# A change to a kernel

A Trainium2 kernel in Tile. Each change is traced through the code before it is run; then its result is given, and at the end why.

## The inputs

From the reference program:

~~~python
D_MODEL = 1024
BATCH = 1
SEQ = 512
DEPTH = 1
MEM_LEN = 256
HEAD_DIM = 64
N_MIXERS = 4
MIX_W = 256
Q_BLOCK = 128
NSA_HEADS = 4
NSA_KV_HEADS = 2
NSA_GROUP = NSA_HEADS // NSA_KV_HEADS
CMP_LEN = 32
CMP_STRIDE = 16
CMP_HID = 256
SEL_BLOCK = 64
SEL_TOPK = 8
WINDOW = 512
FORCE_SCORE = 1e4
SB_HEADS = 4
RNN_W = 256
RNN_BLOCKS = 4
RNN_BW = RNN_W // RNN_BLOCKS
CONV_W = 4
LRU_C = 8.0
MLA_HEADS = 4
MLA_Q_RANK = 192
MLA_KV_RANK = 128
MLA_NOPE = 64
MLA_ROPE = 32
MLA_V = 64
ROPE_THETA = 10000.0
X_HEADS = 4
X_HEAD_DIM = 128
N_GROUPS = 4
EXPERTS_PER_GROUP = 8
N_EXPERTS = N_GROUPS * EXPERTS_PER_GROUP
TOPK_IN_GROUP = 2
D_EXPERT = 512
EXPERT_CHUNK = 256
DN_ALPHA = (2.0 * DEPTH) ** 0.25
DN_BETA = (8.0 * DEPTH) ** -0.25
LN_EPS = 1e-5
RMS_EPS = 1e-6
IN_OFFSETS = tuple(int(o) for o in np.concatenate([[0], np.cumsum(IN_SPLITS)[:-1]]))
N_IN = sum(IN_SPLITS)
kernel_name = 'hybrid_nsa_sb_rglru_mla_hmoe_deepnorm'
~~~

The reference program's inputs, by name, type and shape:

~~~text
x: float32 [1, 512, 1024]
mem: float32 [1, 256, 1024]
w_in: float32 [1, 1024, 6764]
nsa_cmp_pos: float32 [1, 2, 32, 64]
nsa_cmp_w1: float32 [1, 2, 2048, 256]
nsa_cmp_w2: float32 [1, 2, 256, 64]
rnn_conv_w: float32 [1, 4, 256]
rnn_conv_b: float32 [1, 256]
rnn_ga_w: float32 [1, 4, 64, 64]
rnn_ga_b: float32 [1, 256]
rnn_gx_w: float32 [1, 4, 64, 64]
rnn_gx_b: float32 [1, 256]
rnn_lambda: float32 [1, 256]
mla_q_norm: float32 [1, 192]
mla_kv_norm: float32 [1, 128]
mla_w_uq: float32 [1, 192, 384]
mla_w_ukv: float32 [1, 128, 512]
w_branch: float32 [1, 4, 256, 1024]
w_out: float32 [1, 1024, 1024]
ln1_g: float32 [1, 1024]
ln1_b: float32 [1, 1024]
x_wq: float32 [1, 1024, 512]
x_wkv: float32 [1, 1024, 1024]
x_wo: float32 [1, 512, 1024]
ln2_g: float32 [1, 1024]
ln2_b: float32 [1, 1024]
moe_rg_w: float32 [1, 1024, 4]
moe_rg_b: float32 [1, 4]
moe_re_w: float32 [1, 1024, 32]
moe_re_b: float32 [1, 32]
moe_w_gu: float32 [1, 32, 1024, 1024]
moe_w_down: float32 [1, 32, 512, 1024]
ln3_g: float32 [1, 1024]
ln3_b: float32 [1, 1024]
~~~

## The kernel

This version passes the check below. Parts that the changes do not touch are left out, as marked.

~~~python
from contextlib import ExitStack
import numpy as np
import concourse.bass as bass
import concourse.bacc as bacc
import concourse.tile as tile
from concourse import mybir
from concourse.bass_utils import run_bass_kernel_spmd
F32 = mybir.dt.float32
F32R = mybir.dt.float32r
BF16 = mybir.dt.bfloat16
I32 = mybir.dt.int32
U32 = mybir.dt.uint32
AF = mybir.ActivationFunctionType
ALU = mybir.AluOpType
AX = mybir.AxisListType
PSUM = bass.MemoryType.PSUM
S = 512
D = 1024
NT = 4
NK = 8
E = 32
ALPHA = 2.0 ** 0.25
NEG = -1.0e30
SLOT = 64
SHARED = ((0, 0), (0, 1))
RW = 40
RING = 9, 3, 8, 4, 3, 4
IN_BUFS = 23
S_BUFS = 8
SW = 520
BR_BUFS = 4
_W = (256, 128, 128, 128, 128, 128, 128, 12, 256, 256, 256, 256, 256, 192, 128, 32, 4096)
_O = np.concatenate([[0], np.cumsum(_W)[:-1]]).astype(int)
(O_AQ, O_AKC, O_AVC, O_AKS, O_AVS, O_AKW, O_AVW, O_AG, O_BQ, O_BK, O_BV, O_CX, O_CG, O_DCQ, O_DCKV,
 O_DKR, O_MG) = [int(o) for o in _O]
N_IN = int(sum(_W))
T_KC, T_VC, T_Q0, T_Q1, T_KS, T_KW, T_MIX, T_BQ0, T_BQ1, T_BK0, T_BK1, T_CKV, T_CQ, T_X0, T_X1, T_G0, T_G1 = range(17)
def _r(a, n):
    return np.arange(a, a + n)
_TILES = [
# ... lines 41 to 46 left out
_C_IDENT = 0
_C_ALIBI = 128
_C_CAUSAL = _C_ALIBI + 512
_C_SB1 = _C_CAUSAL + 512
_C_SB0 = _C_SB1 + 128
_C_END = _C_SB0 + 128
_C_CMP = _C_END
_C_ROPE = _C_CMP + 512
_C_PERM = _C_ROPE + 512
_C_ALL = _C_PERM + 128
_M_IOTA = 0
_M_IDX = 0
_M_GRP = 256
_M_END = _M_GRP + 32
_M_TRI = _M_END
_M_ALL = _M_TRI + 128
_P_CONVW = 0
_P_CONVB = 8
_P_GAB = 10
_P_GXB = 12
_P_LAM = 14
_P_QN = 16
_P_KVN = 18
_P_POS = 19
_P_W2 = 51
_P_END = _P_W2 + 256
# ... lines 73 to 104 left out
def _ktiles(w, n):
    k, c = w.shape
    return np.ascontiguousarray(w.reshape(k // 128, 128, c // n, n).transpose(2, 1, 0, 3))
# ... lines 108 to 138 left out
    dn = g["moe_w_down"][0].reshape(E, 2, 2, 128, 2, 512)
# ... lines 140 to 168 left out
def f32(ap):
    return ap.bitcast(F32)
class K:
    def __init__(self, tc, a, dbg=None):
        self.tc, self.nc, self.a, self.dbg = tc, tc.nc, a, dbg or {}
        self.n = 0
    def t(self, pool, shape, dt=F32, tag=None, bufs=None):
        self.n += 1
        kw = {} if bufs is None else {"bufs": bufs}
        return pool.tile(shape, dt, tag=tag, name=f"{tag}_{self.n}", **kw)
    def pool(self, st, name, bufs=1, **kw):
        return st.enter_context(self.tc.tile_pool(name=name, bufs=bufs, **kw))
    def dump(self, name, ap):
        if name in self.dbg:
            self.nc.sync.dma_start(self.dbg[name], ap)
    def raw(self, src, wp=None):
        t = self.t(wp or self.wp, [128, 1024], F32, "raw", 3)
        self.nc.sync.dma_start(t, src)
        return t
    def split(self, h, l, src):
        self.nc.scalar.activation(h, src, AF.Copy)
        self.nc.vector.tensor_tensor(l, src, f32(h), op=ALU.subtract)
    def wsplit(self, src, pool=False, r=None, wp=None):
        r = self.raw(src, wp) if r is None else r
        h = self.t(wp or self.wp, [128, 1024], F32R, "wh", 2 if wp is None else 3)
        l = self.t(wp or self.wp, [128, 1024], F32R, "wl", 2 if wp is None else 3)
        self.nc.scalar.activation(h, r, AF.Copy)
        (self.nc.gpsimd if pool else self.nc.vector).tensor_tensor(l, r, f32(h), op=ALU.subtract)
        return h, l
    def recip(self, t):
        for i in range(0, t.shape[1], 128):
            self.nc.vector.reciprocal(t[:, i:i + 128], t[:, i:i + 128])
    def mm(self, out, lhsT, rhs, start, stop):
        self.nc.tensor.matmul(out, lhsT, rhs, start=start, stop=stop, skip_group_check=True)
    def mm3(self, out, pairs, start=True, stop=True):
        n = len(pairs)
        for s in range(3):
            for i, (lh, ll, rh, rl) in enumerate(pairs):
                self.mm(out, ll if s == 2 else lh, rl if s == 1 else rh, start and s == 0 and i == 0,
                        stop and s == 2 and i == n - 1)
    def build(self):
        with ExitStack() as st:
            self.base = self.pool(st, "base")
            self.ident = self.t(self.base, [128, 128], F32, "ident")
            with ExitStack() as sw:
                self.wp = self.pool(sw, "wp")
                self.front()
                self.right = self.pool(st, "right", side="right")
                self.mid(st)
            self.moe(st)
# ... lines 219 to 269 left out
    def cc(self, o, n):
        return self.cst[:, o - 128:o - 128 + n]
    def pp(self, o, n=1):
        return self.prm[:, o:o + n]
# ... lines 274 to 278 left out
        def weight(i, half):
            r, h, l = [z[:, 512 * half:512 * half + 512] for z in w[i]]
            nc.sync.dma_start(r, a["winf"][(T_KC, T_VC)[i]][:, 512 * half:512 * half + 512])
            nc.scalar.activation(h, r, AF.Copy)
            (nc.gpsimd if i else nc.vector).tensor_tensor(l, r, f32(h), op=ALU.subtract)
        def column(k):
            r = self.t(self.ip, [128, 512], F32, "in", IN_BUFS)
            nc.sync.dma_start(r, a["xT"][k])
            self.split(self.XH[:, k, :], self.XL[:, k, :], r)
# ... lines 288 to 298 left out
    def first_proj(self, w):
        ps = [self.t(self.ps, [128, 512], F32, "mm", 3) for _ in range(2)]
        for i in range(2):
            for k in range(NK):
                _, h, l = [z[:, 128 * k:128 * k + 128] for z in w[i]]
                for s, (x, y) in enumerate(((h, self.XH), (h, self.XL), (l, self.XH))):
                    self.mm(ps[i], x, y[:, k, :], k == 0 and s == 0, k == NK - 1 and s == 2)
        return ps
    def proj(self, t, r=None):
        h, l = self.wsplit(self.a["winf"][t], r=r)
        ps = self.t(self.ps, [128, 512], F32, "mm", 3)
        self.mm3(ps, [(h[:, 128 * k:128 * k + 128], l[:, 128 * k:128 * k + 128], self.XH[:, k, :], self.XL[:, k, :])
                      for k in range(NK)])
        return ps
    def copy_out(self, ps, tag=None, bufs=None):
        t = self.t(self.ip, [128, 512], F32, tag, bufs) if tag else self.t(self.fp, [128, SW], F32, "S", S_BUFS)[:, :512]
        self.nc.scalar.activation(t, ps, AF.Copy)
        return t
    def stack_q(self, ps, scales=(1.0, 1.0)):
        nc = self.nc
        out = []
        for i in range(2):
            own, oth = slice(64 * i, 64 * i + 64), slice(64 - 64 * i, 128 - 64 * i)
            s = self.t(self.ip, [128, 512], F32R, "in", IN_BUFS)
            nc.scalar.activation(s[own], ps[own], AF.Copy, scale=scales[i])
            nc.vector.scalar_tensor_tensor(s[oth], ps[own], scales[i], f32(s[own]), op0=ALU.mult, op1=ALU.subtract)
            out.append(s)
        return out
# ... lines 327 to 339 left out
    def nsa_gates(self):
        nc = self.nc
        p = self.t(self.ps, [128, 512], F32, "t", 2)
        for q in range(NT):
            nc.tensor.transpose(p[:, 128 * q:128 * q + 128], self.tmix[:, 128 * q:128 * q + 128], self.ident)
        g = self.t(self.cp, [128, 4, 12], F32, "g12")
        nc.scalar.activation(g, p.rearrange("p (q c) -> p q c", c=128)[:, :, 96:108], AF.Tanh, scale=0.5)
        nc.vector.tensor_scalar(g, g, 0.5, 0.5, op0=ALU.mult, op1=ALU.add)
        self.g12 = g
    def values(self):
        acc = [self.t(self.ps, [128, 512], F32, "mm", 3) for _ in range(3)] + [self.t(self.ps, [128, 512], F32, "o", 1)]
# ... lines 351 to 361 left out
    def gelu2(self, x, n):
        nc = self.nc
        s = self.stile()[:, :n]
        nc.scalar.activation(s, x, AF.Square)
        nc.vector.tensor_scalar(s, s, 0.044715, 1.0, op0=ALU.mult, op1=ALU.add)
        nc.vector.tensor_tensor(s, s, x, op=ALU.mult)
        nc.scalar.activation(s, s, AF.Tanh, scale=float(np.sqrt(2.0 / np.pi)))
        nc.vector.scalar_tensor_tensor(s, s, 1.0, x, op0=ALU.add, op1=ALU.mult)
        return s
    def stile(self):
        return self.t(self.fp, [128, SW], F32, "S", S_BUFS)
# ... lines 373 to 375 left out
        for i, src in enumerate(srcs):
# ... lines 377 to 396 left out
    def compress_hidden(self, c):
        ph = self.chid
        r = [[], []]
        for j in range(2):
            for i in range(2):
                t = self.t(self.ip, [128, 512], F32, "in", IN_BUFS)
                self.nc.sync.dma_start(t, self.a["w1"][2 * c + i][:, 512 * j:512 * j + 512])
                r[i].append(t)
        for j in range(4):
            for i in range(2):
                self.mm(ph[64 * i:64 * i + 64, 0:256], self.cw[i][c // 2][:, 4 * (c % 2) + j].rearrange("p g c -> p (g c)"),
                        r[i][j // 2][:, 256 * (j % 2):256 * (j % 2) + 256], c == 0 and j == 0, c == 3 and j == 3)
# ... lines 409 to 415 left out
        pt = self.t(self.ps, [128, 512], F32, "t", 2)
        for k in range(2):
            nc.tensor.transpose(pt[:, 128 * k:128 * k + 128], hid[:, 128 * k:128 * k + 128], self.ident)
        hT = self.stile()[:, :256].rearrange("p (k c) -> p k c", c=128)
# ... lines 420 to 461 left out
        pt = self.t(self.ps, [128, 512], F32, "t", 2)
# ... lines 463 to 466 left out
    def transposed(self, ptiles):
# ... lines 468 to 483 left out
        return sorted(out, key=lambda z: z[0])
    def softmax(self, score, bias, scale, gate=None):
        nc, fp = self.nc, self.fp
        sm = self.t(fp, [128, 2, 4], F32, "sm", 4)
        tiles = []
# ... lines 489 to 505 left out
    def score64(self, qs, kh, kl):
        def f(q):
            n = max(256, 128 * (q + 1))
            ps = self.t(self.ps, [128, 512], F32, "s", 2)
            for i, k in enumerate((kh, kl)):
                self.mm(ps[:, :n], qs[:, 128 * q:128 * q + 128], k[:, :n], i == 0, i == 1)
            return ps
        return f
    def pv(self, o, half, pts, vcol, start, stop):
        for kt, p in pts:
            self.mm(o[64 * half:64 * half + 64, 128 * kt:512], self.v[kt][:, vcol:vcol + 64], p,
                    start and kt == 0, stop and kt == NT - 1)
    def branch(self, o):
        h = self.t(self.fp, [128, 512], F32R, "brh", BR_BUFS)
        l = self.t(self.fp, [128, 512], F32R, "brl", BR_BUFS)
        self.split(h, l, o)
        return h, l
# ... lines 523 to 536 left out
    def sb_proj(self):
        qs = self.stack_q(self.proj(T_BQ0)) + self.stack_q(self.proj(T_BQ1))
        ks = self.stack_k(self.proj(T_BK0)) + self.stack_k(self.proj(T_BK1))
        return qs, ks
# ... lines 541 to 571 left out
        nc, fp, ip, ps = self.nc, self.fp, self.ip, self.ps
# ... lines 573 to 658 left out
                def score(q, qh=qh, ql=ql, kh=khs[h], kl=kls[h]):
                    n = max(256, 128 * (q + 1))
                    sp = self.t(ps, [128, 512], F32, "s", 2)
                    tk = slice(128 * q, 128 * q + 128)
                    self.mm3(sp[:, :n], [(qh[0:96, tk], ql[0:96, tk], kh[0:96, :n], kl[0:96, :n])])
                    return sp
# ... lines 665 to 774 left out
    def mixed(self, mix):
        nc = self.nc
        self.XH = self.t(self.base, [128, 8, 512], F32R, "XH")
        self.XL = self.t(self.base, [128, 8, 512], F32R, "XL")
        for d in range(8):
            nc.scalar.activation(self.XH[:, d, :], mix[d], AF.Copy, scale=0.5)
            nc.vector.scalar_tensor_tensor(self.XL[:, d, :], mix[d], 0.5, f32(self.XH[:, d, :]), op0=ALU.mult, op1=ALU.subtract)
    def load_ln(self, pool, name, tag=None, bufs=None):
        src = self.a[name]
        out = []
        for i in range(2):
            t = self.t(pool, [128, 1024], F32, tag[i] if tag else f"ln{i}", bufs)
            self.nc.gpsimd.dma_start(t, bass.AP(tensor=src.tensor, offset=src.offset + 1024 * i, ap=[[0, 128], [1, 1024]]))
            out.append(t)
        return out
    def residual(self, stat, q, ch, p, scale):
        z = self.xt[q][:, 512 * ch:512 * ch + 512]
        self.nc.vector.scalar_tensor_tensor(z, z, scale, p, op0=ALU.mult, op1=ALU.add, accum_out=stat[:, ch:ch + 1])
    def norm_whole(self, z, stat, scr):
        nc = self.nc
        c = lambda i: stat[:, i:i + 1]
        nc.vector.tensor_scalar(c(2), c(0), c(1), -1.0 / D, op0=ALU.add, op1=ALU.mult)
        nc.scalar.activation(scr, z, AF.Square, bias=c(2), accum_out=c(3))
        nc.vector.tensor_scalar(c(4), c(3), 1.0 / D, 1e-5, op0=ALU.mult, op1=ALU.add)
        nc.gpsimd.tensor_tensor(c(5), c(4), self.mhalf, op=ALU.pow)
    def norm_square(self, stat, q, ch, scr):
        c = lambda i: stat[:, i:i + 1]
        if ch == 0:
            self.nc.vector.tensor_scalar(c(6), c(0), -2.0 / D, None, op0=ALU.mult)
        cs = slice(512 * ch, 512 * ch + 512)
        self.nc.scalar.activation(scr, self.xt[q][:, cs], AF.Square, bias=c(6), accum_out=c(3 + ch))
    def norm_stats(self, stat, n=1):
        nc = self.nc
        c = lambda i: stat[:, i * n:i * n + n]
        nc.vector.tensor_tensor(c(2), c(0), c(1), op=ALU.add)
        nc.vector.tensor_scalar(c(2), c(2), -1.0 / D, None, op0=ALU.mult)
        nc.vector.tensor_tensor(c(7), c(2), c(6), op=ALU.subtract)
        nc.vector.tensor_tensor(c(7), c(7), c(7), op=ALU.mult)
        nc.vector.tensor_scalar(c(7), c(7), -1.0, 1e-5, op0=ALU.mult, op1=ALU.add)
        nc.vector.tensor_tensor(c(3), c(3), c(4), op=ALU.add)
        nc.vector.scalar_tensor_tensor(c(3), c(3), 1.0 / D, c(7), op0=ALU.mult, op1=ALU.add)
        nc.vector.tensor_copy(c(7), c(2))
        nc.gpsimd.tensor_tensor(c(5), c(3), self.mhalf.to_broadcast([128, n]), op=ALU.pow)
        nc.gpsimd.tensor_tensor(c(6), c(2), c(5), op=ALU.mult)
    def norm_apply(self, z, stat, gb):
        nc = self.nc
        c = lambda i: stat[:, i:i + 1]
        for h in range(2):
            cs = slice(512 * h, 512 * h + 512)
            nc.vector.scalar_tensor_tensor(z[:, cs], z[:, cs], c(2), gb[0][:, cs], op0=ALU.add, op1=ALU.mult)
            nc.vector.scalar_tensor_tensor(z[:, cs], z[:, cs], c(5), gb[1][:, cs], op0=ALU.mult, op1=ALU.add)
    def restore(self, mp, ps):
        nc = self.nc
        self.xt = [self.t(self.right, [128, 1024], F32, f"xt{q}", 1) for q in range(NT)]
        for ch in range(2):
            gb = []
            for i in range(2):
                p = self.t(ps, [128, 512], F32, "acc", 4)
                for k in range(4):
                    r = NK * i + 4 * ch + k
                    self.mm(p[:, 128 * k:128 * k + 128], self.gbt[:, r:r + 1].to_broadcast([128, 128]), self.ident, True, True)
                gb.append(p)
            cs = slice(512 * ch, 512 * ch + 512)
            for q in range(NT):
                z = self.xt[q][:, cs]
                nc.gpsimd.tensor_tensor(z, f32(self.XH[:, q, cs]), f32(self.XL[:, q, cs]), op=ALU.add)
                nc.vector.tensor_tensor(z, z, gb[0], op=ALU.mult)
                nc.vector.tensor_tensor(z, z, gb[1], op=ALU.add)
    def mid(self, outer):
        nc, a = self.nc, self.a
        self.xt = []
        for q in range(NT):
            t = self.t(self.right, [128, 1024], F32, f"xt{q}")
            nc.gpsimd.dma_start(t, a["x"][128 * q:128 * q + 128])
            self.xt.append(t)
        self.mhalf = self.t(self.right, [128, 1], F32, "mhalf1")
        nc.gpsimd.memset(self.mhalf, -0.5)
        self.mc = self.t(self.right, [128, _M_END], F32, "mc")
        nc.gpsimd.dma_start(self.mc, a["mcst"][:, :_M_END])
        self.ops = self.pool(outer, "ops", space=PSUM)
        with ExitStack() as st:
# ... lines 856 to 861 left out
            ml = self.t(mw, [128, 8, 256], F32R, "ml")
            gb = self.load_ln(mg, "ln1")
            stat = [self.t(mq, [128, 8], F32, "stat", 8) for _ in range(NT)]
            XH, XL = self.XH, self.XL
            with ExitStack() as sw:
                pre = self.pool(sw, "pre", side="right")
                for ch in range(2):
# ... lines 869 to 901 left out
            TH = self.t(self.base, [128, 8, 512], F32R, "XH")
            TL = self.t(self.base, [128, 8, 512], F32R, "XL")
# ... lines 904 to 919 left out
            def project(f):
                h, l = self.wsplit(a["wq"][f])
                p = self.t(ps, [128, 512], F32, "acc", 4)
                self.mm3(p, [(h[:, 128 * k:128 * k + 128], l[:, 128 * k:128 * k + 128], TH[:, k, :], TL[:, k, :])
                             for k in range(NK)])
                qh = self.t(mp, [128, 512], F32R, "qh", 3)
                ql = self.t(mp, [128, 512], F32R, "ql", 3)
                self.split(qh, ql, p)
                qs.append((qh, ql))
# ... lines 929 to 994 left out
            for q in range(NT):
                tk = slice(128 * q, 128 * q + 128)
                zT = self.t(self.wp, [128, 1024], F32, "raw", 3).rearrange("p (k c) -> p k c", c=128)
                for ch in range(2):
                    cs = slice(512 * ch, 512 * ch + 512)
                    p = self.t(ps, [128, 512], F32, "acc", 4)
                    self.mm3(p, [(oh[:, k, tk], ol[:, k, tk], wo[k][0][:, cs], wo[k][1][:, cs]) for k in range(4)])
                    with self.tc.high_priority():
                        self.residual(stat[q], q, ch, p, ALPHA)
                        self.norm_square(stat[q], q, ch, self.t(mq, [128, 1024], BF16, "sq")[:, :512])
                        p = self.t(ps, [128, 512], F32, "t", 2)
                        for k in range(4):
                            kk = 4 * ch + k
                            nc.tensor.transpose(p[:, 128 * k:128 * k + 128], self.xt[q][:, 128 * kk:128 * kk + 128], self.ident)
                        nc.scalar.activation(zT[:, 4 * ch:4 * ch + 4, :], p.rearrange("p (k c) -> p k c", c=128), AF.Copy)
                with self.tc.high_priority():
                    self.norm_stats(stat[q])
                    pl = self.t(ps, [128, 512], F32, "s" if q < NT - 1 else "t", 2)
                    for k in range(NK):
                        self.mm(pl[:RW, :128], rw[:, k, :], zT[:, k, :], k == 0, k == NK - 1)
                    lt = self.t(mq, [128, 128], F32, "lt", 2)
                    nc.vector.tensor_copy(lt[:RW], pl[:RW, :128])
                    nc.tensor.transpose(pl[:, 128:128 + RW], lt[:RW], self.ident[:RW, :RW])
                    self.route(mq, q, pl[:, 128:128 + RW], pl[:, 256:256 + E], rb, stat[q])
                z = self.xt[q]
                nc.scalar.activation(z, z, AF.Identity, scale=stat[q][:, 5:6], bias=stat[q][:, 6:7])
                nc.scalar.activation(self.XH[:, q, :], z, AF.Copy)
                for ch in range(2):
                    cs = slice(512 * ch, 512 * ch + 512)
                    (nc.vector if q == NT - 1 and ch else nc.gpsimd).tensor_tensor(self.XL[:, q, cs], z[:, cs], f32(self.XH[:, q, cs]), op=ALU.subtract)
    def route_init(self, mq, tri):
        rp = self.right
        self.tri = self.t(rp, [128, 256], BF16, "tri")
        self.nc.gpsimd.dma_start(tri, self.a["mcst"][:, _M_TRI:_M_ALL])
        self.nc.vector.tensor_copy(self.tri[:, 0:128], tri)
        self.nc.vector.memset(self.tri[:, 128:256], 1.0)
        self.ones = tri
        self.nc.vector.memset(tri, 1.0)
        self.asg = [self.t(rp, [128, E], BF16, f"asg{q}") for q in range(NT)]
        self.cum = [self.t(rp, [128, E], BF16, f"cum{q}") for q in range(NT)]
        self.rk = [self.t(rp, [128, 2], F32, f"rk{q}") for q in range(NT)]
        self.sids = self.t(rp, [128, 2 * NT], F32, "sids")
        self.sid = [self.sids[:, 2 * q:2 * q + 2] for q in range(NT)]
        self.w = self.t(rp, [128, 4, 2], F32, "w")
        self.lg4 = self.t(rp, [128, 4, RW], F32, "lg4")
        self.mx4 = self.t(rp, [128, 4, 2, 8], F32, "mx4")
        self.eidx = [self.t(rp, [128, 2], F32, f"eidx{q}") for q in range(NT)]
        self.cnt = self.t(rp, [128, 1], I32, "cnti")
    def router_weights(self, mid, mp, ps, rw, rb, gbt):
        nc = self.nc
        bw = self.t(mid, [128, 512], F32, "PT", 4)[:, :8 * RW].rearrange("p (k c) -> p k c", c=RW)
        sw = self.t(mp, [128, 2, RW], F32, "sw")
        nc.vector.tensor_tensor(bw, rw, gbt[:, 8:16].unsqueeze(2).to_broadcast([128, 8, RW]), op=ALU.mult)
        nc.vector.tensor_tensor(rw, rw, gbt[:, 0:8].unsqueeze(2).to_broadcast([128, 8, RW]), op=ALU.mult)
        for i, w in enumerate((rw, bw)):
            nc.vector.tensor_reduce(sw[:, i], w.rearrange("p k c -> p c k"), axis=AX.X, op=ALU.add)
        p = self.t(ps, [128, 512], F32, "s", 2)
        self.mm(p[:, :2 * RW], self.ones, sw.rearrange("p a c -> p (a c)"), True, True)
        nc.vector.tensor_copy(rb[:, 0], p[:, 0:RW])
        nc.vector.tensor_tensor(rb[:, 1], rb[:, 1], p[:, RW:2 * RW], op=ALU.add)
    def route(self, mp, q, logits, pr, rb, stat):
        nc = self.nc
        io = self.mc[:, _M_IOTA:_M_IOTA + E]
# ... lines 1058 to 1079 left out
        rk, sid = self.rk[q], self.sid[q]
# ... lines 1081 to 1083 left out
        nc.vector.scalar_tensor_tensor(sid, ei, float(SLOT), rk, op0=ALU.mult, op1=ALU.add)
# ... lines 1085 to 1090 left out
    def route_weights(self, mp, ps):
        nc = self.nc
        gl, mx, w = self.lg4[:, :, 0:4], self.mx4, self.w
        sc = self.t(mp, [128, 3, 4], F32, "wsc")
        c = lambda i: sc[:, i].unsqueeze(2)
        p = self.t(ps, [128, 512], F32, "s", 2)
        self.mm(p[:, 0:E], self.tri[:, 128:256], self.cum[NT - 1], True, True)
        nc.vector.tensor_reduce(sc[:, 0, 0:1], p[:, 0:E], axis=AX.X, op=ALU.max)
        nc.vector.tensor_copy(self.cnt, sc[:, 0, 0:1])
        nc.vector.tensor_tensor(gl, gl, mx[:, :, 0, 0:1].to_broadcast([128, 4, 4]), op=ALU.subtract)
        nc.scalar.activation(gl, gl, AF.Exp)
        nc.vector.tensor_tensor(c(0), mx[:, :, 1, 1:2], mx[:, :, 1, 0:1], op=ALU.subtract)
        nc.scalar.activation(c(0), c(0), AF.Exp)
        nc.vector.tensor_reduce(sc[:, 1], gl, axis=AX.X, op=ALU.add)
        nc.vector.scalar_tensor_tensor(c(2), c(0), 1.0, c(1), op0=ALU.add, op1=ALU.mult)
        nc.vector.reciprocal(w[:, :, 0:1], c(2))
        nc.vector.tensor_tensor(w[:, :, 1:2], w[:, :, 0:1], c(0), op=ALU.mult)
    def onehots(self, rel, n):
        nc = self.nc
        oh = [self.t(self.m0, [128, 256], F32R, f"oh{q}")[:, :n] for q in range(NT)]
        io = self.mc[:, _M_IOTA:_M_IOTA + n]
        for q in range(NT):
            t = self.t(self.m0, [128, 256], F32, "wt", 3)[:, :n]
            nc.vector.tensor_scalar(t, io, rel[q][:, 0:1], None, op0=ALU.is_equal)
            nc.vector.scalar_tensor_tensor(oh[q], io, rel[q][:, 1:2], t, op0=ALU.is_equal, op1=ALU.add)
        return oh
    def weigh(self, rel, n):
        nc = self.nc
        io = self.mc[:, _M_IOTA:_M_IOTA + n]
        wo = [self.t(self.m0, [128, 256], F32, f"oh{q}")[:, :n] for q in range(NT)]
        for q in range(NT):
            t = [self.t(self.m0, [128, 256], F32, "wt", 3)[:, :n] for _ in range(2)]
            for j in range(2):
                nc.vector.tensor_scalar(t[j], io, rel[q][:, j:j + 1], self.w[:, q, j:j + 1], op0=ALU.is_equal, op1=ALU.mult)
            nc.vector.tensor_tensor(wo[q], t[0], t[1], op=ALU.add)
        return wo
    def gather(self, ps, oh, n, dst, first=False):
        blocks = [self.t(ps, [128, 2, 256], F32, "acc", 4) for _ in range(4)] if first else None
        order = [(q, b) for q in range(NT) for b in range(4)] if first else [(q, b) for b in range(4) for q in range(NT)]
        p = None
        for q, b in order:
            if first:
                p = blocks[b]
            elif q == 0:
                p = self.t(ps, [128, 2, 256], F32, "s", 2)
            for i in range(2):
                d = 2 * b + i
                for j, xs in enumerate((self.XH, self.XL)):
                    self.mm(p[:, i, :n], xs[:, q, 128 * d:128 * d + 128], oh[q], q == 0 and i == 0 and j == 0, q == NT - 1 and j == 1)
            if q == NT - 1:
                for k, t in enumerate(dst):
                    w = t.shape[2]
                    for d in (2 * b, 2 * b + 1):
                        self.nc.scalar.activation(t[:, d, :], p[:, d - 2 * b, w * k:w * k + w], AF.Identity,
                                                  scale=self.gbt[:, d:d + 1], bias=self.gbt[:, NK + d:NK + d + 1])
    def slots(self, mp, ps, wo, cols):
        nc = self.nc
        n = cols.stop - cols.start
        pt = self.t(ps, [128, 512], F32, "s", 2)
        for q in range(NT):
            nc.tensor.transpose(pt[:n, 128 * q:128 * q + 128], wo[q][:, cols], self.ident)
        ohT = self.t(mp, [128, 512], F32R, "ohT", 2)
        ws = self.t(mp, [128, 1], F32, "ws", 3)
        nc.scalar.activation(ohT[:n], pt[:n], AF.Copy, accum_out=ws[:n])
        nc.vector.tensor_scalar(ohT[:n], pt[:n], 0.0, None, op0=ALU.not_equal)
        return ohT, ws
    def combine(self, ps, rows, ohT, yh, yl, last=None, scale=1.0):
        n = 0
        for ch in range(2):
            cs = slice(512 * ch, 512 * ch + 512)
            for q in range(NT):
                p = self.t(ps, [128, 512], F32, "acc", 4) if last is not None and n % 3 else self.t(ps, [128, 512], F32, "s", 2)
                n += 1
                self.mm(p, ohT[:rows, 128 * q:128 * q + 128], yh[:rows, cs], True, False)
                self.mm(p, ohT[:rows, 128 * q:128 * q + 128], yl[:rows, cs], False, True)
                z = self.xt[q][:, cs]
                if last is None:
                    self.nc.vector.scalar_tensor_tensor(z, z, scale, p, op0=ALU.mult, op1=ALU.add)
                else:
                    self.residual(last[0][q], q, ch, p, 1.0)
                    last[1](q, ch)
    def halves(self, mp):
        t = self.t(mp, [128, 1024], F32, "hh", 1)
        return t[:, :512], t[:, 512:]
    def chunk(self, src):
        self.cn += 1
        if self.cn - 1 in self.once:
            pool, tag = self.once[self.cn - 1]
            t = self.t(pool, [128, 1024], F32, tag, 1)
            self.nc.sync.dma_start(t, src)
            return t
        i = self.ci % sum(RING)
        self.ci += 1
        for pool, n in zip(self.rings, RING):
            if i < n:
                break
            i -= n
        t = self.t(pool, [128, 1024], F32, "ring", n)
        self.nc.sync.dma_start(t, src)
        return t
    def load_pair(self, p):
        a = self.a
        gu = [[], []]
        dn = [[], []]
        for k in range(NK):
            for i in range(2):
                gu[i].append(self.chunk(a["gu"][2 * p + i, k]))
        for k in range(4):
            for i in range(2):
                dn[i].append(self.chunk(a["dn"][2 * p + i, k]))
        return gu, dn
    def hidden(self, ps, xg, gu, tag):
        pg = [self.t(ps, [128, 512], F32, tag, 4 if tag == "acc" else 2) for _ in range(2)]
        for k in range(NK):
            for ch in range(2):
                for i in (1, 0):
                    self.mm(pg[ch][64 * i:64 * i + 64], xg[:, k, 64 * i:64 * i + 64],
                            gu[i][k][:, 512 * ch:512 * ch + 512], k == 0, k == NK - 1)
        return pg
    def down(self, mp, ps, pg, ws, dn, last=False):
        nc = self.nc
        h, hT = self.halves(mp)
        with self.tc.high_priority():
            nc.scalar.activation(h, pg[0], AF.Silu)
            nc.vector.tensor_tensor(h, h, pg[1], op=ALU.mult)
            pt = self.t(ps, [128, 512], F32, "s", 2)
            for k in range(4):
                nc.tensor.transpose(pt[:, 128 * k:128 * k + 128], h[:, 128 * k:128 * k + 128], self.ident)
            nc.scalar.activation(hT, pt, AF.Copy)
        py = [self.t(ps, [128, 512], F32, "t", 2) for _ in range(2)]
        for ch in range(2):
            for k in range(4):
                for i in (1, 0):
                    self.mm(py[ch][64 * i:64 * i + 64], hT[:, 128 * k + 64 * i:128 * k + 64 * i + 64],
                            dn[i][2 * ch + k // 2][:, 512 * (k % 2):512 * (k % 2) + 512], k == 0, k == 3)
        yh = self.t(self.m2, [128, 1024], F32R, "yh", 1)
        yl = self.t(self.m2, [128, 1024], F32R, "yl", 1)
        for ch in range(2):
            cs = slice(512 * ch, 512 * ch + 512)
            if last:
                nc.vector.tensor_scalar(yh[:, cs], py[ch], ws, None, op0=ALU.mult)
            else:
                nc.scalar.activation(yh[:, cs], py[ch], AF.Copy, scale=ws)
            nc.vector.scalar_tensor_tensor(yl[:, cs], py[ch], ws, f32(yh[:, cs]), op0=ALU.mult, op1=ALU.subtract)
        return yh, yl
    def overflow(self, m1, mp, ps):
        nc, tc, a = self.nc, self.tc, self.a
        most = nc.values_load(self.cnt[0:1, 0:1], min_val=0, max_val=S)
        with tc.If(most > SLOT):
            off = self.t(mp, [128, 1], F32, "off")
            eid = self.t(mp, [128, 1], F32, "eid")
            nc.vector.memset(off, 0.0)
            with tc.For_i(SLOT, most, SLOT):
                nc.vector.tensor_scalar(off, off, float(SLOT), None, op0=ALU.add)
                nc.vector.memset(eid, 0.0)
                with tc.For_i(0, E, 1) as e:
                    self.overflow_expert(m1, mp, ps, off, eid, a["gu"][bass.ds(e, 1)], a["dn"][bass.ds(e, 1)])
                    nc.vector.tensor_scalar(eid, eid, 1.0, None, op0=ALU.add)
    def overflow_expert(self, m1, mp, ps, off, eid, gu, dn):
# ... lines 1250 to 1256 left out
        xg = self.t(mp, [128, 8, 128], F32, "xg", 2)[:, :, :SLOT]
        self.gather(ps, oh, SLOT, [xg])
        wo = self.weigh(rel, SLOT)
        ohT, ws = self.slots(m1, ps, wo, slice(0, SLOT))
        def stream(src, n, parts):
            for c in range(n):
                w = self.t(self.m2, [128, 1024], F32, ("yh", "yl")[c % 2], 1)
                nc.sync.dma_start(w, src[0, c])
                for i in range(2):
                    out, lhs, start, stop = parts(c, i)
                    self.mm(out[:SLOT], lhs, w[:, 512 * i:512 * i + 512], start, stop)
        pg = [self.t(ps, [128, 512], F32, "acc", 4) for _ in range(2)]
        stream(gu, NK, lambda c, i: (pg[i], xg[:, c, :], c == 0, c == NK - 1))
        h, hT = self.halves(mp)
        nc.scalar.activation(h[:SLOT], pg[0][:SLOT], AF.Silu)
        nc.vector.tensor_tensor(h[:SLOT], h[:SLOT], pg[1][:SLOT], op=ALU.mult)
        pt = self.t(ps, [128, 512], F32, "s", 2)
        for k in range(4):
            nc.tensor.transpose(pt[:, SLOT * k:SLOT * k + SLOT], h[:SLOT, 128 * k:128 * k + 128], self.ident[:SLOT, :SLOT])
        nc.scalar.activation(hT[:, :4 * SLOT], pt[:, :4 * SLOT], AF.Copy)
        py = [self.t(ps, [128, 512], F32, "t", 2) for _ in range(2)]
        stream(dn, 4, lambda c, i: (py[c // 2], hT[:, SLOT * (2 * (c % 2) + i):SLOT * (2 * (c % 2) + i) + SLOT],
                                    c % 2 + i == 0, c % 2 + i == 2))
        yh = self.t(self.m2, [128, 1024], F32R, "yh", 1)
        yl = self.t(self.m2, [128, 1024], F32R, "yl", 1)
        for ch in range(2):
            cs = slice(512 * ch, 512 * ch + 512)
            nc.scalar.activation(yh[:SLOT, cs], py[ch][:SLOT], AF.Copy, scale=ws[:SLOT])
            nc.vector.scalar_tensor_tensor(yl[:SLOT, cs], py[ch][:SLOT], ws[:SLOT], f32(yh[:SLOT, cs]), op0=ALU.mult, op1=ALU.subtract)
        self.combine(ps, SLOT, ohT, yh, yl)
    def moe(self, st):
        nc, ps = self.nc, self.ops
        self.ci = 0
        pool = lambda name: self.pool(st, name, reuse_waits="tile")
        rings = [pool(f"ring{c}") for c in "FEC"]
        self.m0 = pool("moe0")
        rings.append(pool("ringD"))
        self.m2 = pool("moe2")
        mp = m1 = pool("moe1")
        self.rings = [self.ringA, pool("ringB")] + rings[2:] + [rings[1], rings[0]]
        self.once = {13: (self.m2, "yh"), 14: (self.m2, "yl"), 15: (mp, "hh")}
        self.once.update({16 + q: (self.right, f"xt{q}") for q in range(NT)})
        self.cn = 0
        n = E // 2
        def prep(qd):
            if qd:
                nc.vector.tensor_scalar(self.sids, self.sids, -256.0, None, op0=ALU.add)
            oh = self.onehots(self.sid, 256)
            xg = [self.t(mp, [128, 8, 128], F32, "xg", 2) for _ in range(2)]
            self.gather(ps, oh, 256, xg, qd == 0)
            return xg
        def slots(b):
            return self.slots(m1, ps, wo, slice(128 * b, 128 * b + 128))
        wts = {0: self.load_pair(0)}
        xgs = prep(0)
        done = None
        for p in range(n):
            if p + 1 < n:
                wts[p + 1] = self.load_pair(p + 1)
            gu, dn = wts.pop(p)
            if done is not None:
                self.combine(ps, 128, *done, scale=ALPHA if p == 1 else 1.0)
            if p == n // 2 - 1:
                self.overflow(m1, mp, ps)
            pg = self.hidden(ps, xgs[p % 2], gu, "acc" if p else "t")
            if p == 0:
                self.route_weights(m1, ps)
                for q in range(NT):
                    self.dump(f"sid{q}", self.sid[q])
                    self.dump(f"wt{q}", self.w[:, q])
                wo = self.weigh(self.sid, 256)
                ohT, ws = slots(0)
            if p % 2 == 0:
                following = slots(1)
            elif p + 1 < n:
                xgs = prep((p + 1) // 2)
                wo = self.weigh(self.sid, 256)
                following = slots(0)
            done = (ohT, *self.down(mp, ps, pg, ws, dn, p == n - 1))
            if p == 0:
                self.restore(m1, ps)
                for q in range(NT):
                    self.dump(f"x2_{q}", self.xt[q])
            ohT, ws = following
        gb = self.load_ln(mp, "ln3", ("xg", "xg"), 2)
        sums = self.t(mp, [128, 32], F32, "stat")
        stat = [sums.rearrange("p (i q) -> p q i", q=NT)[:, q] for q in range(NT)]
        def finish(q, ch):
            self.norm_square(stat[q], q, ch, self.t(mp, [128, 2048], BF16, "hh", 1)[:, :512])
            if ch == 0:
                return
            if q == NT - 1:
                self.norm_stats(sums, NT)
                for h in range(2):
                    for q in range(NT):
                        output(q, h)
        def output(q, h):
            cs = slice(512 * h, 512 * h + 512)
            z, g, b = self.xt[q][:, cs], gb[0][:, cs], gb[1][:, cs]
            mean, rstd, shift = [stat[q][:, i:i + 1] for i in (7, 5, 6)]
            if (h, q) in SHARED:
                nc.scalar.activation(z, z, AF.Identity, scale=rstd, bias=shift)
                nc.gpsimd.tensor_tensor(z, z, g, op=ALU.mult)
                nc.gpsimd.tensor_tensor(z, z, b, op=ALU.add)
            else:
                nc.vector.scalar_tensor_tensor(z, z, mean, g, op0=ALU.add, op1=ALU.mult)
                nc.vector.scalar_tensor_tensor(z, z, rstd, b, op0=ALU.mult, op1=ALU.add)
            nc.sync.dma_start(self.a["out"][128 * q:128 * q + 128, cs], z)
        self.combine(ps, 128, *done, (stat, finish))
_IN = ("cst", "mcst", "x", "xT", "winf", "wv", "wing", "wbr", "wout", "wq", "wk", "wxv", "memT", "wxo", "ln1", "ln2", "ln3",
       "rw", "rb", "gbt", "gu", "dn", "w1", "prm", "wsm")
def kernel(**inputs):
    arrays = _prep(inputs)
    nc = bacc.Bacc("TRN2", target_bir_lowering=False, num_devices=1)
    a = {n: nc.dram_tensor(n, arrays[n].shape, F32, kind="ExternalInput").ap() for n in _IN}
    a["out"] = nc.dram_tensor("out", (S, D), F32, kind="ExternalOutput").ap()
    with tile.TileContext(nc, schedule_with_timeline_sim=True) as tc:
        K(tc, a).build()
    r = run_bass_kernel_spmd(nc, [arrays], core_ids=[0])
    return r.results[0]["out"].reshape(1, S, D)
~~~

## The check

Each version is built for the chip and then run in the instruction-level simulator with its race detector on. The run must end, and the outputs must be finite and agree with the reference within bounds. A version can fail by a data race, a semaphore race, a deadlock, NaN or inf, wrong values, a read of memory that it has not written, or a refusal by the build. The simulator fills memory that was never written with NaN and refuses most reads of bytes that still belong to an earlier tile. Tile gives a tile its slot at its first write; tiles of one tag take their slots in the order in which the code first writes them, while other ready work may be reordered; a deadlock over slots is found when the kernel is built.

## Change 1, to the kernel above

~~~diff
--- before.py
+++ after.py
@@ -823,23 +823,25 @@
             cs = slice(512 * h, 512 * h + 512)
             nc.vector.scalar_tensor_tensor(z[:, cs], z[:, cs], c(2), gb[0][:, cs], op0=ALU.add, op1=ALU.mult)
             nc.vector.scalar_tensor_tensor(z[:, cs], z[:, cs], c(5), gb[1][:, cs], op0=ALU.mult, op1=ALU.add)
-    def restore(self, mp, ps):
+    def gains(self, ps, ch):
+        out = []
+        for i in range(2):
+            p = self.t(ps, [128, 512], F32, "acc", 4)
+            for k in range(4):
+                r = NK * i + 4 * ch + k
+                self.mm(p[:, 128 * k:128 * k + 128], self.gbt[:, r:r + 1].to_broadcast([128, 128]), self.ident, True, True)
+            out.append(p)
+        return out
+    def restore(self, gb):
         nc = self.nc
         self.xt = [self.t(self.right, [128, 1024], F32, f"xt{q}", 1) for q in range(NT)]
         for ch in range(2):
-            gb = []
-            for i in range(2):
-                p = self.t(ps, [128, 512], F32, "acc", 4)
-                for k in range(4):
-                    r = NK * i + 4 * ch + k
-                    self.mm(p[:, 128 * k:128 * k + 128], self.gbt[:, r:r + 1].to_broadcast([128, 128]), self.ident, True, True)
-                gb.append(p)
             cs = slice(512 * ch, 512 * ch + 512)
             for q in range(NT):
                 z = self.xt[q][:, cs]
-                nc.gpsimd.tensor_tensor(z, f32(self.XH[:, q, cs]), f32(self.XL[:, q, cs]), op=ALU.add)
-                nc.vector.tensor_tensor(z, z, gb[0], op=ALU.mult)
-                nc.vector.tensor_tensor(z, z, gb[1], op=ALU.add)
+                (nc.gpsimd if q < 2 else nc.vector).tensor_tensor(z, f32(self.XH[:, q, cs]), f32(self.XL[:, q, cs]), op=ALU.add)
+                nc.vector.tensor_tensor(z, z, gb[ch][0], op=ALU.mult)
+                nc.vector.tensor_tensor(z, z, gb[ch][1], op=ALU.add)
     def mid(self, outer):
         nc, a = self.nc, self.a
         self.xt = []
@@ -1021,7 +1023,7 @@
                 nc.scalar.activation(self.XH[:, q, :], z, AF.Copy)
                 for ch in range(2):
                     cs = slice(512 * ch, 512 * ch + 512)
-                    (nc.vector if q == NT - 1 and ch else nc.gpsimd).tensor_tensor(self.XL[:, q, cs], z[:, cs], f32(self.XH[:, q, cs]), op=ALU.subtract)
+                    nc.gpsimd.tensor_tensor(self.XL[:, q, cs], z[:, cs], f32(self.XH[:, q, cs]), op=ALU.subtract)
     def route_init(self, mq, tri):
         rp = self.right
         self.tri = self.t(rp, [128, 256], BF16, "tri")
@@ -1155,30 +1157,24 @@
         nc.vector.tensor_scalar(ohT[:n], pt[:n], 0.0, None, op0=ALU.not_equal)
         return ohT, ws
     def combine(self, ps, rows, ohT, yh, yl, last=None, scale=1.0):
-        n = 0
-        for ch in range(2):
+        def step(ch, q, p):
             cs = slice(512 * ch, 512 * ch + 512)
-            for q in range(NT):
-                p = self.t(ps, [128, 512], F32, "acc", 4) if last is not None and n % 3 else self.t(ps, [128, 512], F32, "s", 2)
-                n += 1
-                self.mm(p, ohT[:rows, 128 * q:128 * q + 128], yh[:rows, cs], True, False)
-                self.mm(p, ohT[:rows, 128 * q:128 * q + 128], yl[:rows, cs], False, True)
-                z = self.xt[q][:, cs]
-                if last is None:
-                    self.nc.vector.scalar_tensor_tensor(z, z, scale, p, op0=ALU.mult, op1=ALU.add)
-                else:
-                    self.residual(last[0][q], q, ch, p, 1.0)
-                    last[1](q, ch)
+            self.mm(p, ohT[:rows, 128 * q:128 * q + 128], yh[:rows, cs], True, False)
+            self.mm(p, ohT[:rows, 128 * q:128 * q + 128], yl[:rows, cs], False, True)
+            z = self.xt[q][:, cs]
+            if last is None:
+                self.nc.vector.scalar_tensor_tensor(z, z, scale, p, op0=ALU.mult, op1=ALU.add)
+            else:
+                self.residual(last[0][q], q, ch, p, 1.0)
+                last[1](q, ch)
+        for i in range(2 * NT):
+            p = self.t(ps, [128, 512], F32, "acc", 4) if last is not None and i % 3 else self.t(ps, [128, 512], F32, "s", 2)
+            step(i // NT, i % NT, p)
+            yield
     def halves(self, mp):
         t = self.t(mp, [128, 1024], F32, "hh", 1)
         return t[:, :512], t[:, 512:]
     def chunk(self, src):
-        self.cn += 1
-        if self.cn - 1 in self.once:
-            pool, tag = self.once[self.cn - 1]
-            t = self.t(pool, [128, 1024], F32, tag, 1)
-            self.nc.sync.dma_start(t, src)
-            return t
         i = self.ci % sum(RING)
         self.ci += 1
         for pool, n in zip(self.rings, RING):
@@ -1188,6 +1184,26 @@
         t = self.t(pool, [128, 1024], F32, "ring", n)
         self.nc.sync.dma_start(t, src)
         return t
+    def load_first(self):
+        a = self.a
+        src = []
+        for p in range(2):
+            src += [a["gu"][2 * p + i, k] for k in range(NK) for i in range(2)]
+            src += [a["dn"][2 * p + i, k] for k in range(4) for i in range(2)]
+        ring = [j for j in range(len(src)) if j not in self.once]
+        got = {}
+        for j in ring[:20] + [16, 17, 13, 14, 18] + ring[20:31] + [19, 15] + ring[31:]:
+            if j in self.once:
+                pool, tag = self.once[j]
+                got[j] = self.t(pool, [128, 1024], F32, tag, 1)
+                self.nc.sync.dma_start(got[j], src[j])
+            else:
+                got[j] = self.chunk(src[j])
+        w = {}
+        for p in range(2):
+            c = [got[24 * p + j] for j in range(24)]
+            w[p] = [c[0:16:2], c[1:16:2]], [c[16::2], c[17::2]]
+        return w
     def load_pair(self, p):
         a = self.a
         gu = [[], []]
@@ -1199,24 +1215,26 @@
             for i in range(2):
                 dn[i].append(self.chunk(a["dn"][2 * p + i, k]))
         return gu, dn
-    def hidden(self, ps, xg, gu, tag):
-        pg = [self.t(ps, [128, 512], F32, tag, 4 if tag == "acc" else 2) for _ in range(2)]
-        for k in range(NK):
-            for ch in range(2):
-                for i in (1, 0):
-                    self.mm(pg[ch][64 * i:64 * i + 64], xg[:, k, 64 * i:64 * i + 64],
-                            gu[i][k][:, 512 * ch:512 * ch + 512], k == 0, k == NK - 1)
-        return pg
-    def down(self, mp, ps, pg, ws, dn, last=False):
+    def hidden(self, pg, xg, gu, k):
+        for ch in range(2):
+            for i in (1, 0):
+                self.mm(pg[ch][64 * i:64 * i + 64], xg[:, k, 64 * i:64 * i + 64],
+                        gu[i][k][:, 512 * ch:512 * ch + 512], k == 0, k == NK - 1)
+    def activate(self, mp, ps, pg, fill):
         nc = self.nc
         h, hT = self.halves(mp)
         with self.tc.high_priority():
             nc.scalar.activation(h, pg[0], AF.Silu)
             nc.vector.tensor_tensor(h, h, pg[1], op=ALU.mult)
-            pt = self.t(ps, [128, 512], F32, "s", 2)
+        fill()
+        pt = self.t(ps, [128, 512], F32, "s", 2)
+        with self.tc.high_priority():
             for k in range(4):
                 nc.tensor.transpose(pt[:, 128 * k:128 * k + 128], h[:, 128 * k:128 * k + 128], self.ident)
             nc.scalar.activation(hT, pt, AF.Copy)
+        return hT
+    def down(self, ps, hT, ws, dn, last=False):
+        nc = self.nc
         py = [self.t(ps, [128, 512], F32, "t", 2) for _ in range(2)]
         for ch in range(2):
             for k in range(4):
@@ -1283,7 +1301,8 @@
             cs = slice(512 * ch, 512 * ch + 512)
             nc.scalar.activation(yh[:SLOT, cs], py[ch][:SLOT], AF.Copy, scale=ws[:SLOT])
             nc.vector.scalar_tensor_tensor(yl[:SLOT, cs], py[ch][:SLOT], ws[:SLOT], f32(yh[:SLOT, cs]), op0=ALU.mult, op1=ALU.subtract)
-        self.combine(ps, SLOT, ohT, yh, yl)
+        for _ in self.combine(ps, SLOT, ohT, yh, yl):
+            pass
     def moe(self, st):
         nc, ps = self.nc, self.ops
         self.ci = 0
@@ -1296,7 +1315,6 @@
         self.rings = [self.ringA, pool("ringB")] + rings[2:] + [rings[1], rings[0]]
         self.once = {13: (self.m2, "yh"), 14: (self.m2, "yl"), 15: (mp, "hh")}
         self.once.update({16 + q: (self.right, f"xt{q}") for q in range(NT)})
-        self.cn = 0
         n = E // 2
         def prep(qd):
             if qd:
@@ -1307,37 +1325,47 @@
             return xg
         def slots(b):
             return self.slots(m1, ps, wo, slice(128 * b, 128 * b + 128))
-        wts = {0: self.load_pair(0)}
+        engines = self.tc.manual_schedule(engines={nc.tensor.engine, nc.sync.engine})
+        engines.__enter__()
+        wts = self.load_first()
         xgs = prep(0)
         done = None
         for p in range(n):
-            if p + 1 < n:
+            work = iter(()) if done is None else self.combine(ps, 128, *done, scale=ALPHA if p == 1 else 1.0)
+            if p == n // 2 - 1:
+                ohT, ws = slots(p % 2)
+                for _ in work:
+                    pass
+                self.overflow(m1, mp, ps)
+            if 0 < p < n - 1:
                 wts[p + 1] = self.load_pair(p + 1)
             gu, dn = wts.pop(p)
-            if done is not None:
-                self.combine(ps, 128, *done, scale=ALPHA if p == 1 else 1.0)
-            if p == n // 2 - 1:
-                self.overflow(m1, mp, ps)
-            pg = self.hidden(ps, xgs[p % 2], gu, "acc" if p else "t")
+            pg = [self.t(ps, [128, 512], F32, "acc" if p else "t", 4 if p else 2) for _ in range(2)]
+            for k in range(NK):
+                self.hidden(pg, xgs[p % 2], gu, k)
+                if p and k == 3 and p != n // 2 - 1:
+                    ohT, ws = slots(p % 2)
+                if k >= (2 if p != 1 else 5):
+                    next(work, None)
+            gb = []
+            def fill():
+                if p == 0:
+                    gb.append(self.gains(ps, 0))
+                for _ in work:
+                    pass
+            hT = self.activate(mp, ps, pg, fill)
             if p == 0:
+                gb.append(self.gains(ps, 1))
                 self.route_weights(m1, ps)
-                for q in range(NT):
-                    self.dump(f"sid{q}", self.sid[q])
-                    self.dump(f"wt{q}", self.w[:, q])
                 wo = self.weigh(self.sid, 256)
                 ohT, ws = slots(0)
-            if p % 2 == 0:
-                following = slots(1)
-            elif p + 1 < n:
+            if p % 2 and p + 1 < n:
                 xgs = prep((p + 1) // 2)
                 wo = self.weigh(self.sid, 256)
-                following = slots(0)
-            done = (ohT, *self.down(mp, ps, pg, ws, dn, p == n - 1))
+            done = (ohT, *self.down(ps, hT, ws, dn, p == n - 1))
             if p == 0:
-                self.restore(m1, ps)
-                for q in range(NT):
-                    self.dump(f"x2_{q}", self.xt[q])
-            ohT, ws = following
+                self.restore(gb)
+        engines.__exit__(None, None, None)
         gb = self.load_ln(mp, "ln3", ("xg", "xg"), 2)
         sums = self.t(mp, [128, 32], F32, "stat")
         stat = [sums.rearrange("p (i q) -> p q i", q=NT)[:, q] for q in range(NT)]
@@ -1362,7 +1390,8 @@
                 nc.vector.scalar_tensor_tensor(z, z, mean, g, op0=ALU.add, op1=ALU.mult)
                 nc.vector.scalar_tensor_tensor(z, z, rstd, b, op0=ALU.mult, op1=ALU.add)
             nc.sync.dma_start(self.a["out"][128 * q:128 * q + 128, cs], z)
-        self.combine(ps, 128, *done, (stat, finish))
+        for _ in self.combine(ps, 128, *done, (stat, finish)):
+            pass
 _IN = ("cst", "mcst", "x", "xT", "winf", "wv", "wing", "wbr", "wout", "wq", "wk", "wxv", "memT", "wxo", "ln1", "ln2", "ln3",
        "rw", "rb", "gbt", "gu", "dn", "w1", "prm", "wsm")
 def kernel(**inputs):
~~~

### Trace

1. Hunks in order.
- `gains`/`restore`: gain matmuls move out to `gains(ps, ch)`, two "acc" banks per call. `restore(gb)` reads `gb[ch][0]`, `gb[ch][1]`, and its add for q 2 and 3 moves to the Vector engine.
- `mid`: the last `XL` half moves to GpSimd.
- `combine`: becomes a generator, one step per (ch, q), tags "s"/"acc".
- `chunk`/`load_first`: the `once` placement moves; pairs 0 and 1 are loaded in a new order.
- `hidden`: one k per call, with `pg` made by the caller. `activate` splits from `down` and calls `fill` before `pt`.
- `overflow_expert`: drains the generator.
- `moe`: `manual_schedule` for the tensor and sync engines; `slots`, `load_pair` and `combine` are repositioned; the final combine is drained.

2. `load_first` indices. `src` holds 24 chunks per pair: gu at 2k+i, dn at 16 to 23. `once` holds 13 to 19, so `ring` is 0..12 and 20..47, 41 entries. The order `ring[:20]`, five, `ring[20:31]`, `[19, 15]`, `ring[31:]` covers 20+5+11+2+10 = 48, each once. `c[0:16:2]` is gu with i=0, and `c[16::2]` is dn with i=0 (16, 18, 20, 22). That matches `dn[i][2 * ch + k // 2]`. `ci` ends at 41, what the old 48 calls minus seven gave.

3. Can the sync queue, now in program order, block something the tensor queue needs? RING sums to 31, so `ring[31:]` (j 38..47) reuses positions 0..9, which are j 0..9, gu k 0..4 of pair 0. Those wait for `hidden` at p=0. Every chunk of pair 0, including 15 and 19, stands ahead of them. Chunks 16 to 19 wait for the old `xt` tiles, whose last printed readers are the `XH` copy and `XL` subtraction in `mid`, with nothing in the expert loop. No cycle here.

4. `load_pair(p+1)` is written before `hidden(p)`. At p=1 it takes positions 41..64, over 10..33. Position 33 is j=40, the first dn chunk of pair 1, released in `down` at p=1. A middle trip: chunk c of pair p+1 takes the ring position of chunk c-7 of pair p for c≥7, and of pair p-1 for c<7. The sync queue waits on tensor work of trip p; that work reads only pair p, already queued ahead. The last call is p=14, loading pair 15, under `if 0 < p < n - 1`.

5. Trip p=7 has the `tc.If`, a discrete unit. Would a load queued before it wait on work after it? The load of pair 8 would, on `hidden(7)`. The code calls `self.overflow(...)` first and `load_pair` afterwards. The load of pair 7, emitted at p=6, waits at most on `down(6)`, also before the branch. That question is closed by statement order.

6. Live tiles across the branch. `ohT` has two slots. At p=7 `slots(1)` writes pair 7's, then `for _ in work: pass` finishes with pair 6's, leaving one slot for `overflow_expert`. `xg`: `xgs[0]` was last read at p=6 and `xgs[1]` is still live, so one slot remains for the single overflow tile. `wo` of the quad is no longer read after `slots(1)`, so the "oh" slots can be reused. `yh`, `yl` and `hh` are also finished. Lines of `overflow_expert` are partly left out; its `rel` source is not visible, but `sids` has the same three shifts as before.

7. PSUM at p=0: `gather` takes four "acc" and evacuates them. `pg` takes both "t". `fill` puts gains(0) in two "acc"; `pt` takes "s"; gains(1) takes two more "acc". `route_weights` and `slots(0)` use "s", the second waiting for a slot until `pt` (by `hT`'s copy) or `route_weights`' own tile is released. `py` needs "t", released by the Silu and the multiplication in `activate`. All these releases precede in the text.

8. Trip p=1: `pg` needs the banks of gains(0). Their readers are the ch=0 multiplies and adds in `restore`, which write `xt0..3`. Those slots hold chunks 16..19, last read by `down(0)`'s ch=0 matmuls, earlier on the tensor queue. So in-order `hidden(1)` waits on Vector work that waits, for q 0 and 1 through GpSimd's add, on tensor work that is earlier on the queue.

9. Could the interleaved generator strand a slot? At p=2, steps run for k=2..7 (six), and the remaining two in `fill`; at p=1, three then five. `pt` is taken after `fill()`, so its "s" slot does not sit open while combine tiles are requested. `slots(p % 2)` at k=3 takes one "s", copied out by ScalarE and compared by Vector, then released. `pg` holds two "acc" while the steps use "s", since `last is None`.

10. Are the yields using old values? `done` is unpacked when `self.combine` is called, so `ohT` rebinding at k=3 does not reach it. `scale` is bound then too. New `yh`/`yl` (one slot) come in `down`, after `fill` drained `work`. `self.xt` is read inside a step, and at p=1 `restore` has already set it.

11. `wo` and `sids`. `slots(1)` at p=1 runs in `hidden`, before `prep(1)` subtracts 256 and `weigh` rebinds `wo`. At p=2, `slots(0)` uses the new quad. `prep` writes both `xg` slots after `hidden(1)` has read `xgs[1]`. At p=15 `prep` is skipped, while `slots(1)` still uses quad 7's `wo`.

12. Accumulation: `pg[ch][64*i:...]` halves are different quadrant pairs, with `start` at k=0 for each. Combine matmuls between them write other banks. The Trainium skill's PSUM page says `first_mm` clears only the bank and quadrants written, so the partial sums survive.

13. Engine legality. GpSimd in `restore` and `mid` touches only SBUF tiles. Vector reads one PSUM operand (`gb`) with `z`, within the skill page's limit of one. `gb` is filled once in `fill` and once after it before `restore(gb)`. The final `i % 3` tag choice equals the old `n % 3`.

14. Does `manual_schedule` accept an `If` inside it? No printed line decides that; it is unknown builder behaviour. The code shows care for it, and the finding cannot rest on it.

15. Weighing: no line yields a wrong operand, an unwritten read or a cycle. The riskiest new access is the in-order ring load around the overflow branch. It is closed by `self.overflow(m1, mp, ps)` standing before `wts[p + 1] = self.load_pair(p + 1)`. The forecast is that the version passes, with a residual chance of a build-time deadlock under the forced order.

Verdict before the run: it passes the check (chance of passing: 82 in 100).

### Result

The version passed the check.

## Why change 1 passed

A near version deadlocked:

~~~text
DeadlockException: Deadlock detected!
Tile oh0_1563_7309 (needed by I-7263, BassTileConditionalBlock from kernel.py::1257) is waiting for a slot of tag 'oh0' of pool 'moe0' (bufs=1); all of that tag's slots are held by oh0_1530_7160.
If the tiles on a line above must be live at the same time, raise bufs= for their tag or give some of them another tag.
  line 1402, in kernel: with tile.TileContext(nc, schedule_with_timeline_sim=True) as tc:
~~~

From that version to this one:

~~~diff
--- before.py
+++ after.py
@@ -1333,5 +1333,5 @@
         for p in range(n):
             work = iter(()) if done is None else self.combine(ps, 128, *done, scale=ALPHA if p == 1 else 1.0)
-            if p == n // 2:
+            if p == n // 2 - 1:
                 ohT, ws = slots(p % 2)
                 for _ in work:
@@ -1344,5 +1344,5 @@
             for k in range(NK):
                 self.hidden(pg, xgs[p % 2], gu, k)
-                if p and k == 3 and p != n // 2:
+                if p and k == 3 and p != n // 2 - 1:
                     ohT, ws = slots(p % 2)
                 if k >= (2 if p != 1 else 5):
~~~

The `If` block is scheduled as one unit, and `weigh` inside `overflow_expert` needs the tags `oh0` to `oh3`, one slot each. The block can be placed only if the outer `wo` has no later reader.

With n = 16 the passing version branches at p = 7. `wo` there is quad 3's, weighed at the end of p = 5: `slots(0)` read it at p = 6, and `slots(p % 2)`, now `slots(1)`, reads it for the last time just before `self.overflow(m1, mp, ps)`. The next `wo` comes from `weigh` at the end of p = 7. So `if p == n // 2 - 1:` keeps it right.

The near version branches at p = 8. Quad 4's `wo` was made at the end of p = 7, and `slots(0)` precedes the block, but `slots(1)` reads it at p = 9, behind the block. The message fits: `oh0_1563_7309`, needed by the conditional block, waits for a slot held by `oh0_1530_7160`; the last `oh0` tile that the code makes before the block is that `wo`. It names no holding reader.

`xg` has the same parity: at p = 8 both slots are live for p = 8 and 9, while the overflow needs one; at p = 7 one is free. That second block is not run by itself.

The rule comes from the code's tags and the message.

On a chip. No chip run of this version is shown, and a pass in the simulator leaves that open.

The trace in hindsight. Step 6 decided it: "`wo` of the quad is no longer read after `slots(1)`" helps only where `slots(1)` stands before the block, and in the near version it stands behind it. The step's `xg` count holds at p = 7. Step 15 names the ring load as riskiest, but that order stands unchanged in the near version, whose run stopped on `oh0`. Step 6 says openly that part of `overflow_expert` is left out; the printed `weigh` call is enough for `oh0`. The pass settles step 14: the build accepts an `If` inside `manual_schedule`. It also settles the build-deadlock doubt left in step 15.

To carry over. When an `If` block that allocates from shared tags moves to another loop trip, list each tag's live tiles at that trip and check that their last readers stand before the block, or that the tag has enough free slots beside them for the block's own tiles. Here that means an odd trip, after the quad's second `slots`.
